# Transformer layer with forgetting attention, latent attention and squared-ReLU MLP

A Trainium2 kernel in raw Bass, and a series of changes to it. Each change is traced through the code, then its result is given.

The weights arrive as one stream of numbered units, which SyncE loads into the four slots of `raw`; ScalarE copies each unit to a float32r high half in `hl`, VectorE subtracts to get the low half, and TensorE multiplies from `hl`. The counting semaphores `unit_loaded`, `unit_hi`, `unit_split` and `unit_used` carry a unit through this ring. `make_groups` gives every weight product a range of units and a pair of PSUM banks, and `wait_for_banks` holds TensorE until the pair's previous product has been read out. ScalarE and VectorE walk the same units and take the drains, softmax steps and part of the norms from the `DUE` lists. Every order between engines comes from hand-written semaphore waits.

## The inputs

The reference program's inputs, by name, type and shape:

~~~text
x: float32 [1, 256, 2048]
attn_norm: float32 [1, 2048]
w_in: float32 [1, 2048, 8008]
fox_f_bias: float32 [1, 8]
q_norm: float32 [1, 512]
w_uq: float32 [1, 512, 1536]
kv_norm: float32 [1, 256]
w_ukv: float32 [1, 256, 2048]
w_mla_branch: float32 [1, 1024, 2048]
w_fox_branch: float32 [1, 1024, 2048]
w_out: float32 [1, 2048, 2048]
mlp_norm: float32 [1, 2048]
w_up: float32 [1, 2048, 8192]
w_down: float32 [1, 8192, 2048]
final_norm: float32 [2048]
~~~

## The kernel

This version passes the check below. Parts that the changes do not touch are left out, as marked.

~~~python
import math
from contextlib import ExitStack
import numpy as np
import concourse.bass as bass
from concourse import mybir
F32 = mybir.dt.float32
F32R = mybir.dt.float32r
ALU = mybir.AluOpType
ACT = mybir.ActivationFunctionType
AX = mybir.AxisListType
P = 128
D = 2048
T = 256
TB = T // P
CHUNK = 64
HEADS = 8
DH = 128
ROPE = 64
Q_LORA, KV_LORA = 512, 256
D_FF = 4 * D
ROPE_THETA = 10000.0
EPS = 1e-6
KT = D // P
KQ, KKV = Q_LORA // P, KV_LORA // P
OFF_CKV = Q_LORA
OFF_KR = OFF_CKV + KV_LORA
OFF_FQ = OFF_KR + ROPE
OFF_FK = OFF_FQ + HEADS * DH
OFF_FV = OFF_FK + HEADS * DH
OFF_FF = OFF_FV + HEADS * DH
OFF_G = OFF_FF + HEADS
UNIT = 1024
SLABS, COLS = 4, 256
WIDE_SLABS, WIDE = 2, 512
RING = 4
WARM_UPS = 6
MLP_PARTS = 2
FF_PART = D_FF // MLP_PARTS
FF_GROUPS = FF_PART // COLS
CHUNKS = D // WIDE
K_FF = FF_PART // P
FOX_SCALE = 1.0 / math.sqrt(DH)
MLA_SCALE = 1.0 / math.sqrt(DH + ROPE)
MASKED = -3.0e38
FF = ROPE
FEATURE, NARROW, TOKEN = "feature", "narrow", "token"
class Group:
    def __init__(self, name, g, kind, u0, units, pair):
        self.name, self.g, self.kind, self.pair = name, g, kind, pair
        self.u0, self.units, self.last = u0, units, u0 + units - 1
def make_groups():
    groups = []
    state = {"u": 0, "main": 0}
    def add(name, g, kind, units, pair=None, shares_unit=False):
        if pair is None:
            pair = 2 * state["main"]
            state["main"] ^= 1
        u0 = state["u"] - units if shares_unit else state["u"]
        groups.append(Group(name, g, kind, u0, units, pair))
        state["u"] = u0 + units
    def short(name, g, pair, shares_unit=False):
        add(name, g, FEATURE, 1, pair, shares_unit)
    add("cq", 0, FEATURE, KT // SLABS)
    add("cq", 1, FEATURE, KT // SLABS)
    add("ckv", 0, FEATURE, KT // SLABS, 4)
    add("krff", 0, NARROW, KT // SLABS // 2, 6)
    for name in ("fq", "fk"):
        for g in range(HEADS * DH // COLS):
            add(name, g, FEATURE, KT // SLABS)
    for g in range(HEADS * DH // WIDE):
        add("fv", g, TOKEN, KT // WIDE_SLABS)
    for g in range(CHUNKS):
        add("gates", g, TOKEN, KT // WIDE_SLABS)
    this, other = 2 * state["main"], 2 - 2 * state["main"]
    add("gates", 4, TOKEN, KT // WIDE_SLABS, this)
    for g, pair in enumerate((4, 6, other, 4)):
        short("uq_nope", g, pair)
    add("gates", 5, TOKEN, KT // WIDE_SLABS, this)
    short("uq_rope", 0, 6)
    short("ukv_k", 0, 4)
    short("ukv_k", 1, other, shares_unit=True)
    add("gates", 6, TOKEN, KT // WIDE_SLABS, this)
    short("uq_rope", 1, 4)
    short("ukv_k", 2, 6)
    short("ukv_k", 3, other, shares_unit=True)
    add("gates", 7, TOKEN, KT // WIDE_SLABS, this)
    add("ukv_v", 0, TOKEN, KKV // WIDE_SLABS, other)
    add("ukv_v", 1, TOKEN, KKV // WIDE_SLABS, 6)
    for name in ("y_fox", "y_mla"):
        for g in range(CHUNKS):
            add(name, g, TOKEN, HEADS // WIDE_SLABS)
    for g in range(CHUNKS):
        add("w_out", g, TOKEN, KT // WIDE_SLABS)
    for part in range(MLP_PARTS):
        for g in range(FF_GROUPS):
            add(f"up{part}", g, FEATURE, KT // SLABS)
        for g in range(CHUNKS):
            add(f"down{part}", g, TOKEN, K_FF // WIDE_SLABS)
    return groups, state["u"]
GROUPS, N_UNITS = make_groups()
BY = {(gr.name, gr.g): gr for gr in GROUPS}
# ... lines 102 to 114 left out
TURN_M = [BY["y_mla", g + 1].u0 + 1 for g in range(3)] + [BY["w_out", 0].u0 + 2]
TURN_H = [BY["w_out", g + 1].u0 + 3 for g in range(3)] + [BY["up0", 0].u0 + 1]
def make_due():
    due = [[] for _ in range(N_UNITS)]
    def after(unit, what, g):
        due[min(unit + RING, N_UNITS - 1)].append((what, g))
    for gr in GROUPS:
        middle = gr.u0 + gr.units // 2 - 1
        if gr.name in ("gates", "y_fox") and gr.g < 4:
            pair = gr.g if gr.name == "gates" else 4 + gr.g
            after(middle, "turned", pair)
            if gr.g < 3:
                after(middle, "scored", pair + 1)
        elif gr.name == "y_mla" and gr.g > 0:
            after(middle, "m turned", gr.g - 1)
        elif gr.name == "w_out":
            if gr.g == 0:
                after(TURN_M[3], "m turned", 3)
            else:
                after(middle, "h turned", gr.g - 1)
        elif gr.name == "up0" and gr.g == 0:
            after(middle, "h turned", 3)
        if gr.name == "cq":
            after(BY["ckv", 0].last - RING, "group", gr)
        else:
            after(gr.last - (gr.units == 1), "group", gr)
        if gr.name in ("gates", "y_fox") and gr.g < 4:
            after(gr.last, "mixed", pair)
        elif gr.name == "fv" and gr.g == 1:
            after(gr.last, "scored", 0)
        elif gr.name == "ukv_v" and gr.g == 1:
            after(gr.last, "scored", 4)
    return due
DUE = make_due()
assert all(TURN_M[g] == BY["y_mla", g + 1].u0 + 1 and TURN_H[g] == BY["w_out", g + 1].u0 + 3 for g in range(3))
C_IDENT = 0
C_MASK_FOX = C_IDENT + P
C_MASK_MLA = C_MASK_FOX + 3 * P
C_COS = C_MASK_MLA + 3 * P
C_SIN = C_COS + T
C_ONE = C_SIN + T
C_PART = C_ONE + 1
C_LEFT = C_PART + 2
C_RIGHT_M = C_LEFT + 2
C_RIGHT_N = C_RIGHT_M + HEADS
C_EPS = C_RIGHT_N + HEADS
C_COUNT = C_EPS + 1
G_ATTN = 0
G_Q = G_ATTN + KT
G_KV = G_Q + KQ
G_MLP = G_KV + KKV
G_FBIAS = G_MLP + KT
G_COUNT = G_FBIAS + 1
# ... lines 168 to 193 left out
def program(nc, stream, x_t, x_n, consts, gains, final_gain, out_n):
    sbuf0 = (nc.sbuf_base + 511) // 512 * 512
    kib = 1024
    def at(name, offset, *shape, dt=F32):
        return nc.alloc_sbuf_tensor_at(name, [P, *shape], dt, offset=sbuf0 + offset)
    raw = at("raw", 0, RING, UNIT)
    hl = at("hl", 16 * kib, RING, 2, UNIT, dt=F32R)
    H = 48 * kib
    o_fox = at("o_fox", H, HEADS, 2, T, dt=F32R)
    resid = at("resid", H, TB, D)
    o = H + 16 * kib
    cst = at("cst", o, C_COUNT)
    gain = at("gain", o + 8 * kib, G_COUNT)
    cols = at("cols", o + 8 * kib + 512, 4, 4)
    part = at("part", o + 9 * kib, 2, 2, T)
    zsum = at("zsum", o + 13 * kib, 2, T)
    square = at("square", o + 15 * kib, TB, WIDE)
    prob = at("prob", o + 19 * kib, 2, 3, P)
    prob_t = at("prob_t", o + 22 * kib, 2, 3, P)
    full = at("full", o + 19 * kib, 2, 2, T)
    assert C_COUNT * 4 <= 8 * kib and G_COUNT * 4 <= 512
    A = o + 25 * kib
    x_hl = at("x_hl", A, KT, 2, T, dt=F32R)
    o_mla = at("o_mla", A, HEADS, 2, T, dt=F32R)
    B = A + 32 * kib
    x_sq = at("x_sq", B, KT, T)
# ... lines 220 to 230 left out
    C = B + 32 * kib
# ... lines 232 to 248 left out
    E = C + 32 * kib
# ... lines 250 to 261 left out
    with ctx:
        sem = lambda name: ctx.enter_context(nc.semaphore(name))
        bank = ctx.enter_context(nc.psum_tensor("bank", [P, 8, 512], F32))
# ... lines 265 to 274 left out
        X_LOADED = (32, 16, 16, 16)
# ... lines 276 to 330 left out
        X_NORM, Q_NORM, KV_NORM, MLP_NORM, LAST_NORM = range(5)
        NORM_BANK = {X_NORM: 7, Q_NORM: 4, KV_NORM: 5}
# ... lines 333 to 336 left out
        FROM_X = ("cq", "ckv", "krff", "fq", "fk")
        LOW_SCALE = {"fq": FOX_SCALE, "uq_nope": MLA_SCALE, "uq_rope": MLA_SCALE}
        def slot_of(u):
            return u % RING
        def chunk(g):
            return slice(WIDE * g, WIDE * g + WIDE)
        @block.sync
        def _(sp):
# ... lines 345 to 347 left out
            for u in range(RING, N_UNITS):
                sp.wait_ge(unit_split, u - RING + 1)
                sp.dma_start(raw[:, slot_of(u)], stream[u]).then_inc(unit_loaded[slot_of(u)], 16)
                if u == BY["down1", 0].u0 + RING:
                    sp.wait_ge(unit_used, BY["down1", 0].u0)
                    sp.dma_start(gain_rows[:], final_gain.partition_broadcast(P)).then_inc(gain_rows_in, 16)
            for tb in range(TB):
# ... lines 355 to 357 left out
                sp.dma_start(out_n[:, tb, D // 2:], final[:, tb, D // 2:]).then_inc(stored, 16)
            sp.wait_ge(stored, 16 * 2 * TB)
        @block.gpsimd
        def _(pool):
# ... lines 362 to 370 left out
            for g in range(2):
# ... lines 372 to 376 left out
                nc.gpsimd.tensor_tensor(qr[:, 2 * g:2 * g + 2], qr_z[:, g], qr_swap[:, g],
                                        ALU.add).then_inc(query_rope_ready, 1)
            pool.wait_ge(unit_used, BY["y_fox", CHUNKS - 1].last + 1)
            pool.dma_start(resid[:], x_n).then_inc(resid_in, 16)
        @block.tensor
        def _(pe):
            def wait_for_banks(gr):
                had = gr.before
                if had is None:
                    return
                if gr.name == "uq_nope" and gr.g < 2:
                    pe.wait_ge(o_split, HEADS // 2)
                elif had.kind != TOKEN:
                    pe.wait_ge(summed, had.n + 1)
                elif had.name == "gates":
                    pe.wait_ge(gate_out, had.n + 1)
                elif had.name in RESID0:
                    pe.wait_ge(resid_done, RESID0[had.name] + had.g + 1)
                else:
                    pe.wait_ge(token_out, had.n + 1)
            def norm_sum(norm, tiles):
                b = NORM_BANK[norm]
                if norm == X_NORM:
                    pe.wait_ge(x_squares_added, 1)
                else:
                    pe.wait_ge(q_squares_added, norm)
                for tb in range(TB):
                    for i, tile in enumerate(tiles):
                        last = nc.tensor.matmul(bank[:, b, T + tb:T + tb + 1], tile[:, tb * P:tb * P + P],
                                                cst[:, C_ONE:C_ONE + 1], start=i == 0, stop=i == len(tiles) - 1)
                last.then_inc(squares_summed, 1)
            def spread(norm):
                pe.wait_ge(rstd_col_done, norm + 1)
                for tb in range(TB):
                    last = nc.tensor.transpose(bank[:, NORM_BANK[norm], tb * P:tb * P + P],
                                               rstd_col[:, norm, tb:tb + 1].broadcast_to([P, P]),
                                               cst[:, C_IDENT:C_IDENT + P])
                last.then_inc(rstd_spread, 1)
            def high_product(ps, slot, col, x, first):
                nc.tensor.matmul(ps, hl[:, slot, 0, col:col + P], x.rearrange("p h t -> p (h t)"),
                                 start=first, stop=False)
            def low_product(ps, slot, col, x, end):
                return nc.tensor.matmul(ps[:, T:], hl[:, slot, 1, col:col + P], x[:, 0], start=False, stop=end)
            def feature_units(gr, tile, first=0, last=None, at_tile=None, before_unit=None):
                for i in range(first, gr.units if last is None else last):
                    u = gr.u0 + i
# ... lines 423 to 434 left out
                    done.then_inc(unit_used, 1)
            def feature_group(gr, tile, **kw):
                wait_for_banks(gr)
                feature_units(gr, tile, **kw)
            def narrow_group(gr, tile):
                wait_for_banks(gr)
                for i in range(gr.units):
# ... lines 442 to 448 left out
                    done.then_inc(unit_used, 1)
            def key_groups(gr, other, tile):
                wait_for_banks(gr)
                wait_for_banks(other)
                u = gr.u0
                pe.wait_ge(unit_split, u + 1)
                for half, one in enumerate((gr, other)):
                    for k in range(KKV):
                        col = UNIT // 2 * half + COLS * k
                        for b in range(2):
                            high_product(bank[:, one.pair + b], slot_of(u), col + P * b, tile[:, k], k == 0)
                        for b in range(2):
                            done = low_product(bank[:, one.pair + b], slot_of(u), col + P * b, tile[:, k],
                                               k == KKV - 1)
                done.then_inc(unit_used, 1)
            def token_units(gr, tile, first=0, last=None, before_unit=None):
                for i in range(first, gr.units if last is None else last):
                    u = gr.u0 + i
                    pe.wait_ge(unit_split, u + 1)
                    if before_unit is not None:
                        before_unit(i)
                    for s in range(WIDE_SLABS):
                        k = WIDE_SLABS * i + s
                        end = k == WIDE_SLABS * gr.units - 1
                        high = hl[:, slot_of(u), 0, WIDE * s:WIDE * s + WIDE]
                        low = hl[:, slot_of(u), 1, WIDE * s:WIDE * s + WIDE]
                        for tb in range(TB):
                            ps, tok = bank[:, gr.pair + tb], slice(tb * P, tb * P + P)
                            nc.tensor.matmul(ps, tile[:, k, 0, tok], high, start=k == 0, stop=False)
                            nc.tensor.matmul(ps, tile[:, k, 0, tok], low, start=False, stop=False)
                            done = nc.tensor.matmul(ps, tile[:, k, 1, tok], high, start=False, stop=end)
                    done.then_inc(unit_used, 1)
            def token_group(gr, tile, **kw):
                wait_for_banks(gr)
                token_units(gr, tile, **kw)
            def scores(i, branch):
                done = i + 4 * (branch == "mla")
                if done:
                    pe.wait_ge(max_ready, done)
                if branch == "fox":
                    pe.wait_ge(bias_ready, i + 1)
                else:
                    pe.wait_ge(key_rope_ready, 1)
                    pe.wait_ge(query_rope_ready, 1 + i // 2)
                    pe.wait_ge(summed, BY["ukv_k", i].n + 1)
                for hh in range(2):
                    h = 2 * i + hh
                    for qs, ks, c0 in ((slice(0, P), slice(0, P), 0), (slice(P, T), slice(0, T), P)):
                        dst = bank[:, 4 + hh, c0:c0 + ks.stop]
                        if branch == "fox":
                            nc.tensor.matmul(dst, fq[:, h, qs], fk[:, h, ks], start=True, stop=False)
                            last = nc.tensor.matmul(dst, left[:, qs], right[:, hh, ks], start=False, stop=True)
                        else:
                            nc.tensor.matmul(dst, qn[:, h, qs], kn[:, h, ks], start=True, stop=False)
                            last = nc.tensor.matmul(dst, qr[:, i, qs], k_rope[:, hh, ks], start=False, stop=True)
                last.then_inc(scored, 1)
            def transposes(i, branch):
                done = i + 4 * (branch == "mla")
                pe.wait_ge(prob_ready, done + 1)
                if branch == "mla" and i == 0:
                    pe.wait_ge(token_out, BY["ukv_v", 1].n + 1)
                if done:
                    pe.wait_ge(o_split, done)
                for hh in range(2):
                    for piece in range(3):
                        last = nc.tensor.transpose(bank[:, 6 + hh, piece * P:piece * P + P],
                                                   prob[:, hh, piece], cst[:, C_IDENT:C_IDENT + P])
                last.then_inc(transposed, 1)
            def mix(i, branch):
                v = v_fox if branch == "fox" else v_mla
                if branch == "fox" and i == 0:
                    pe.wait_ge(token_out, BY["fv", 1].n + 1)
                pe.wait_ge(prob_t_ready, i + 4 * (branch == "mla") + 1)
                for hh in range(2):
                    cs = slice((2 * i + hh) * DH, (2 * i + hh + 1) * DH)
                    nc.tensor.matmul(bank[:, 6, hh * T:hh * T + T], v[:, 0, cs],
                                     prob_t[:, hh, 0:2].rearrange("p b q -> p (b q)"), start=True, stop=False)
                    last = nc.tensor.matmul(bank[:, 6, hh * T + P:hh * T + T], v[:, 1, cs],
                                            prob_t[:, hh, 2], start=False, stop=True)
                last.then_inc(mixed, 1)
            def attend(name, tile, branch):
                scores(0, branch)
                for i in range(4):
                    gr = BY[name, i]
                    wait_for_banks(gr)
                    token_units(gr, tile, last=gr.units // 2)
                    transposes(i, branch)
                    if i < 3:
                        scores(i + 1, branch)
                    token_units(gr, tile, first=gr.units // 2)
                    mix(i, branch)
            def turn(tile, g, pair):
                for f in range(4):
                    for tb in range(TB):
                        c0 = (f % 2) * T + tb * P
                        last = nc.tensor.transpose(bank[:, pair + f // 2, c0:c0 + P],
                                                   tile(tb, slice(P * f, P * f + P)), cst[:, C_IDENT:C_IDENT + P])
                return last
            def turn_m(g):
                pe.wait_ge(merged, g + 1)
                if g >= 2:
                    pe.wait_ge(m_split, g - 1)
                turn(lambda tb, c: gate[:, g, tb, c], g, 4 + 2 * (g % 2)).then_inc(m_turned, 1)
            def turn_h(g):
                pe.wait_ge(resid_done, RESID0["w_out"] + g + 1)
                if g < 2:
                    pe.wait_ge(m_split, CHUNKS)
                else:
                    pe.wait_ge(h_split, g - 1)
                turn(lambda tb, c: resid[:, tb, slice(WIDE * g + c.start, WIDE * g + c.stop)], g,
                     4 + 2 * (g % 2)).then_inc(h_turned, 1)
# ... lines 560 to 562 left out
            def x_ready(k):
                pe.wait_ge(x_split, k + 1)
            def x_norm(i):
                if i == 0:
                    pe.wait_ge(consts_in, 16)
                    norm_sum(X_NORM, [x_sq[:, n] for n in range(4)])
                elif i == 2:
                    spread(X_NORM)
# ... lines 571 to 577 left out
            def spread_q_kv(i):
                if i == 3:
                    spread(Q_NORM)
                    spread(KV_NORM)
            feature_group(BY["fq", 1], x_hl, before_unit=spread_q_kv)
            for g in (2, 3):
                feature_group(BY["fq", g], x_hl)
            for g in range(4):
                feature_group(BY["fk", g], x_hl)
            for g in range(2):
                token_group(BY["fv", g], x_hl)
            pe.wait_ge(scaled, BY["fk", 3].n + 1)
            attend("gates", x_hl, "fox")
            token_group(BY["gates", 4], x_hl)
            pe.wait_ge(norm_split, KQ + KKV)
            for g in range(HEADS * DH // COLS):
                feature_group(BY["uq_nope", g], cq_hl)
            for g in range(2):
                token_group(BY["gates", 5 + g], x_hl)
                feature_group(BY["uq_rope", g], cq_hl)
                key_groups(BY["ukv_k", 2 * g], BY["ukv_k", 2 * g + 1], ckv_hl)
            token_group(BY["gates", 7], x_hl)
            for g in range(2):
                token_group(BY["ukv_v", g], ckv_hl)
            attend("y_fox", o_fox, "mla")
            def mla_ready(i):
                pe.wait_ge(o_split, HEADS // 2 + i + 1)
            token_group(BY["y_mla", 0], o_mla, before_unit=mla_ready)
            for g in range(1, CHUNKS):
                gr = BY["y_mla", g]
                wait_for_banks(gr)
                token_units(gr, o_mla, last=2)
                turn_m(g - 1)
                token_units(gr, o_mla, first=2)
            def m_ready(i):
                pe.wait_ge(m_split, i // 2 + 1)
# ... lines 614 to 624 left out
            def h_ready(i):
                pe.wait_ge(h_split, i + 1)
# ... lines 627 to 637 left out
                def hidden_ready(i, base=FULL0[up]):
                    pe.wait_ge(full_split, base + i + 1)
# ... lines 640 to 642 left out
        def _(act):
            def unit_to_hi(u):
                slot = slot_of(u)
                act.wait_ge(unit_loaded[slot], (u // RING + 1) * 16)
                if u >= RING:
                    act.wait_ge(unit_used, u - RING + 1)
                nc.scalar.activation(hl[:, slot, 0], raw[:, slot], ACT.Copy).then_inc(unit_hi, 1)
            def low_half(gr):
                act.wait_ge(unit_used, gr.last + 1)
                if gr.n >= 2:
                    act.wait_ge(summed, gr.n - 1)
                n = 1 if gr.kind == NARROW else 2
                nc.scalar.activation(part[:, gr.n % 2, 0:n], bank[:, gr.pair:gr.pair + n, T:], ACT.Copy,
                                     scale=LOW_SCALE.get(gr.name, 1.0)).then_inc(low_copied, 1)
            def root(norm, sums, d):
                nc.scalar.activation(std_col[:, norm], sums, ACT.Sqrt, scale=1.0 / d,
                                     bias=cst[:, C_EPS:C_EPS + 1]).then_inc(std_done, 1)
            def norm_root(norm, d):
                act.wait_ge(squares_summed, norm + 1)
                root(norm, bank[:, NORM_BANK[norm], T:T + TB], d)
            def norm_his(norm, kt, src, dst, gcol):
                for k in range(kt):
                    if k % 2 == 0:
                        act.wait_ge(normed, NORMED0[norm] + k // 2 + 1)
                    nc.scalar.activation(dst[:, k, 0], src[:, k], ACT.Copy,
                                         scale=gain[:, gcol + k:gcol + k + 1]).then_inc(norm_hi, 1)
            def exps(i):
                act.wait_ge(max_ready, i + 1)
                for hh in range(2):
                    for q, piece in ((0, slice(0, 1)), (1, slice(1, 3))):
                        c = 2 * q + hh
                        nc.scalar.activation(prob[:, hh, piece], prob[:, hh, piece], ACT.Exp,
                                             bias=cols[:, 1, c:c + 1],
                                             accum_out=cols[:, 2, c:c + 1]).then_inc(exp_done, 1)
            def prob_t_copy(i):
                act.wait_ge(transposed, i + 1)
                nc.scalar.activation(prob_t[:], bank[:, 6:8, 0:3 * P].rearrange("p b (k q) -> p b k q", k=3),
                                     ACT.Copy).then_inc(prob_t_ready, 1)
            def out_hi(i):
                dst = o_fox if i < 4 else o_mla
                act.wait_ge(mixed, i + 1)
                h = 2 * (i % 4)
                nc.scalar.activation(dst[:, h:h + 2, 0], bank[:, 6].rearrange("p (h t) -> p h t", h=2),
                                     ACT.Copy).then_inc(o_hi, 1)
            def gate_chunk(gr):
                act.wait_ge(unit_used, gr.last + 1)
                func = ACT.Copy if gr.g < 4 else ACT.Sigmoid
                for tb in range(TB):
                    ins = nc.scalar.activation(gate[:, gr.g, tb], bank[:, gr.pair + tb], func,
                                               scale=rstd_col[:, X_NORM, tb:tb + 1])
                ins.then_inc(gate_out, 1)
                if gr.g >= 4:
                    if gr.g == 4:
                        act.wait_ge(gate_out, 4)
                    nc.scalar.activation(gate[:, gr.g - 4], gate[:, gr.g - 4], ACT.Sigmoid).then_inc(gate_done, 1)
            def hidden_hi(gr):
                n = FULL0[gr.name] + gr.g
                act.wait_ge(full_ready, n + 1)
                nc.scalar.activation(u_hl[:, 2 * gr.g:2 * gr.g + 2, 0], full[:, gr.g % 2], ACT.Copy).then_inc(full_hi, 1)
            def square_chunk(gr, norm):
                act.wait_ge(resid_done, RESID0[gr.name] + gr.g + 1)
                if norm or gr.g:
                    act.wait_ge(resid_squared, TB * (norm * CHUNKS + gr.g))
                for tb in range(TB):
                    ins = nc.scalar.activation(square[:, tb], resid[:, tb, chunk(gr.g)], ACT.Square,
                                               accum_out=chunk_sq[:, norm, tb, gr.g:gr.g + 1])
                    ins.then_inc(resid_squared, 1)
            act.dma_start(gain[:], gains).then_inc(x_loaded[0], 16)
            def before(u):
                if u == BY["ckv", 0].u0 + 2:
                    act.wait_ge(consts_in, 16)
                    norm_root(X_NORM, D)
            def after(u):
                if u < RING:
                    act.wait_ge(x_loaded[u], X_LOADED[u])
                    for i in range(4 * u, 4 * u + 4):
                        nc.scalar.activation(x_hl[:, i, 0], x_in[:, i], ACT.Copy,
                                             scale=gain[:, G_ATTN + i:G_ATTN + i + 1]).then_inc(x_hi, 1)
                    if u == 3:
                        act.dma_start(cst[:], consts).then_inc(consts_in, 16)
                elif u < 2 * RING:
                    q = u - RING
                    nc.scalar.activation(x_sq[:, 4 * q:4 * q + 4], x_in[:, 4 * q:4 * q + 4],
                                         ACT.Square).then_inc(x_squared, 1)
            def take(gr):
                if gr.name == "gates":
# ... lines 729 to 731 left out
                if gr.name == "ckv":
                    act.wait_ge(scaled, gr.n + 1)
                    nc.scalar.activation(cq_sq[:], cq_z[:], ACT.Square).then_inc(qkv_squared, 1)
                    nc.scalar.activation(ckv_sq[:], ckv_z[:], ACT.Square).then_inc(qkv_squared, 1)
                elif gr.name == "fq" and gr.g == 0:
                    norm_root(Q_NORM, Q_LORA)
# ... lines 738 to 742 left out
                elif gr.name == "fk" and gr.g == 0:
                    act.wait_ge(ff_abs, 1)
                    nc.scalar.activation(ff_c[FF:], ff_b[FF:], ACT.Exp, scale=-1.0).then_inc(ff_exp, 1)
                    act.wait_ge(ff_exp, 1)
                    nc.scalar.activation(ff_b[FF:], ff_c[FF:], ACT.Ln,
                                         bias=cst[FF:, C_ONE:C_ONE + 1]).then_inc(ff_ln, 1)
                elif gr.name == "w_out":
                    square_chunk(gr, 0)
                elif gr.name == "down1":
                    square_chunk(gr, 1)
                elif gr.name in ("up0", "up1"):
                    hidden_hi(gr)
            def m_to_hi(g):
                act.wait_ge(m_turned, g + 1)
                pair = 4 + 2 * (g % 2)
                nc.scalar.activation(m_hl[:, 4 * g:4 * g + 4, 0],
                                     bank[:, pair:pair + 2].rearrange("p b (f t) -> p (b f) t", f=2),
                                     ACT.Copy).then_inc(m_hi, 1)
            def h_to_hi(g):
                act.wait_ge(h_turned, g + 1)
                pair = 4 + 2 * (g % 2)
                for f in range(4):
                    k = 4 * g + f
                    nc.scalar.activation(hn_hl[:, k, 0], bank[:, pair + f // 2, (f % 2) * T:(f % 2) * T + T], ACT.Copy,
                                         scale=gain[:, G_MLP + k:G_MLP + k + 1]).then_inc(h_hi, 1)
            for u in range(N_UNITS):
                before(u)
                unit_to_hi(u)
                after(u)
                for what, g in DUE[u]:
# ... lines 773 to 782 left out
                    else:
                        h_to_hi(g)
            act.wait_ge(last_summed, 1)
            root(LAST_NORM, mean_col[:, 1], D)
            act.wait_ge(gained, CHUNKS // 2)
            act.wait_ge(rstd_col_done, LAST_NORM + 1)
            for tb in range(TB):
                nc.scalar.activation(final[:, tb, :D // 2], final[:, tb, :D // 2], ACT.Copy,
                                     scale=rstd_col[:, LAST_NORM, tb:tb + 1]).then_inc(final_left, 1)
        @block.vector
        def _(dve):
            steps = [0]
            def then_wait(ins):
                steps[0] += 1
                ins.then_inc(vec_step, 1)
                dve.wait_ge(vec_step, steps[0])
            def unit_to_lo(u):
                slot = slot_of(u)
                dve.wait_ge(unit_hi, u + 1)
                nc.vector.tensor_tensor(hl[:, slot, 1], raw[:, slot], hl[:, slot, 0].bitcast(F32),
                                        ALU.subtract).then_inc(unit_split, 1)
            def rstd_both(norm):
                return rstd[:, norm].unsqueeze(1).broadcast_to([P, 2, T])
            def reciprocal_rms(norm):
                dve.wait_ge(std_done, min(norm, MLP_NORM) + 1)
                nc.vector.reciprocal(rstd_col[:, norm], std_col[:, norm]).then_inc(rstd_col_done, 1)
            def take_rstd(norm):
                dve.wait_ge(rstd_spread, norm + 1)
                nc.vector.tensor_copy(rstd[:, norm], bank[:, NORM_BANK[norm], 0:T]).then_inc(rstd_ready, 1)
                dve.wait_ge(rstd_ready, norm + 1)
# ... lines 813 to 849 left out
            def swap_halves(dst, z, rows):
                for q in range(0, rows, 32):
                    ins = nc.vector.tensor_copy(dst[q:q + 32], z[q ^ 32:(q ^ 32) + 32])
                return ins
            def rotate_keys():
                r = slice(0, ROPE)
                then_wait(swap_halves(kr_swap, kr_z, ROPE))
                then_wait(nc.vector.tensor_tensor(kr_swap[r], kr_swap[r], cst[r, C_SIN:C_SIN + T], ALU.mult))
                then_wait(nc.vector.tensor_tensor(kr_z[r], kr_z[r], cst[r, C_COS:C_COS + T], ALU.mult))
                then_wait(nc.vector.tensor_tensor(k_rope[r, 0], kr_z[r], kr_swap[r], ALU.add))
                nc.vector.tensor_copy(k_rope[ROPE:, 1], k_rope[r, 0]).then_inc(key_rope_ready, 1)
            def forget_logits():
                f = slice(FF, P)
                then_wait(nc.vector.tensor_scalar(ff_a[f], kr_z[f], gain[f, G_FBIAS:G_FBIAS + 1], None, ALU.add))
                then_wait(nc.vector.scalar_tensor_tensor(ff_b[f], ff_a[f], -1.0, ff_a[f], ALU.mult, ALU.max))
                nc.vector.tensor_scalar(ff_a[f], ff_a[f], 0.0, None, ALU.min).then_inc(ff_abs, 1)
                dve.wait_ge(ff_abs, 1)
# ... lines 867 to 880 left out
            def bias_factor(i):
                f = slice(FF, P)
                if i:
                    dve.wait_ge(scored, i)
                for hh in range(2):
                    h = 2 * i + hh
                    ins = nc.vector.tensor_scalar(right[f, hh], ff_c[f], cst[f, C_RIGHT_M + h:C_RIGHT_M + h + 1],
                                                  cst[f, C_RIGHT_N + h:C_RIGHT_N + h + 1], ALU.mult, ALU.add)
                ins.then_inc(bias_ready, 1)
# ... lines 890 to 901 left out
            def normalize(i):
                dve.wait_ge(exp_done, 4 * (i + 1))
                then_wait(nc.vector.reciprocal(cols[:, 3], cols[:, 2]))
                for hh in range(2):
                    for q, piece in ((0, slice(0, 1)), (1, slice(1, 3))):
                        c = 2 * q + hh
                        ins = nc.vector.tensor_scalar(prob[:, hh, piece], prob[:, hh, piece],
                                                      cols[:, 3, c:c + 1], None, ALU.mult)
                ins.then_inc(prob_ready, 1)
            def out_lo(i):
                dst = o_fox if i < 4 else o_mla
                dve.wait_ge(o_hi, i + 1)
                h = 2 * (i % 4)
                nc.vector.tensor_tensor(dst[:, h:h + 2, 1], bank[:, 6].rearrange("p (h t) -> p h t", h=2),
                                        dst[:, h:h + 2, 0].bitcast(F32), ALU.subtract).then_inc(o_split, 1)
            def swap_queries(gr):
                dve.wait_ge(summed, gr.n + 1)
                swap_halves(qr_swap[:, gr.g], qr_z[:, gr.g], P).then_inc(qr_swapped, 1)
            def hidden(gr):
                n = FULL0[gr.name] + gr.g
                dve.wait_ge(summed, gr.n + 1)
                nc.vector.scalar_tensor_tensor(full[:, gr.g % 2], zsum[:], 0.0, zsum[:], ALU.max,
                                               ALU.mult).then_inc(full_ready, 1)
                dve.wait_ge(full_hi, n + 1)
                two = slice(2 * gr.g, 2 * gr.g + 2)
                nc.vector.tensor_tensor(u_hl[:, two, 1], full[:, gr.g % 2], u_hl[:, two, 0].bitcast(F32),
                                        ALU.subtract).then_inc(full_split, 1)
            def square_rms():
                dve.wait_ge(resid_squared, TB * CHUNKS)
                then_wait(nc.vector.tensor_reduce(mean_col[:, 0], chunk_sq[:, 0], AX.X, ALU.add))
                then_wait(nc.vector.tensor_scalar(mean_col[:, 0], mean_col[:, 0], 1.0 / D, EPS, ALU.mult, ALU.add))
                nc.vector.reciprocal(rstd_col[:, MLP_NORM], mean_col[:, 0]).then_inc(rstd_col_done, 1)
                dve.wait_ge(rstd_col_done, MLP_NORM + 1)
            def take_tokens(gr):
                dve.wait_ge(unit_used, gr.last + 1)
                both, c = bank[:, gr.pair:gr.pair + 2], chunk(gr.g)
                if gr.name == "fv":
                    for tb in range(TB):
                        ins = nc.vector.tensor_scalar(v_fox[:, tb, c], bank[:, gr.pair + tb],
                                                      rstd_col[:, X_NORM, tb:tb + 1], None, ALU.mult)
                    ins.then_inc(token_out, 1)
                elif gr.name == "ukv_v":
                    if gr.g == 0:
                        dve.wait_ge(query_rope_ready, 2)
                    nc.vector.tensor_copy(v_mla[:, :, c], both).then_inc(token_out, 1)
                elif gr.name == "y_fox":
                    dve.wait_ge(gate_done, gr.g + 1)
                    nc.vector.tensor_tensor(gate[:, CHUNKS + gr.g], gate[:, CHUNKS + gr.g], both,
                                            ALU.mult).then_inc(token_out, 1)
                elif gr.name == "y_mla":
                    nc.vector.tensor_tensor(gate[:, gr.g], gate[:, gr.g], both, ALU.mult).then_inc(token_out, 1)
                    dve.wait_ge(token_out, gr.n + 1)
                    nc.vector.tensor_tensor(gate[:, gr.g], gate[:, gr.g], gate[:, CHUNKS + gr.g],
                                            ALU.add).then_inc(merged, 1)
                elif gr.name == "w_out":
                    if gr.g == 0:
                        dve.wait_ge(resid_in, 16)
                    nc.vector.tensor_tensor(resid[:, :, c], resid[:, :, c], both, ALU.add).then_inc(resid_done, 1)
                    dve.wait_ge(resid_done, RESID0[gr.name] + gr.g + 1)
                else:
                    for tb in range(TB):
                        ins = nc.vector.scalar_tensor_tensor(resid[:, tb, c], bank[:, gr.pair + tb],
                                                             rstd_col[:, MLP_NORM, tb:tb + 1], resid[:, tb, c],
                                                             ALU.mult, ALU.add)
                    ins.then_inc(resid_done, 1)
                    if gr.name == "down1" and gr.g < CHUNKS // 2:
                        if gr.g == 0:
                            dve.wait_ge(gain_rows_in, 16)
                        dve.wait_ge(resid_done, RESID0[gr.name] + gr.g + 1)
                        nc.vector.tensor_tensor(final[:, :, c], resid[:, :, c],
                                                gain_rows[:, c].unsqueeze(1).broadcast_to([P, TB, WIDE]),
                                                ALU.mult).then_inc(gained, 1)
            def m_to_lo(g):
                pair = 4 + 2 * (g % 2)
                dve.wait_ge(m_hi, g + 1)
                nc.vector.tensor_tensor(m_hl[:, 4 * g:4 * g + 4, 1],
                                        bank[:, pair:pair + 2].rearrange("p b (f t) -> p (b f) t", f=2),
                                        m_hl[:, 4 * g:4 * g + 4, 0].bitcast(F32), ALU.subtract).then_inc(m_split, 1)
            def h_to_lo(g):
                pair = 4 + 2 * (g % 2)
                for f in range(4):
                    k = 4 * g + f
                    if f % 2 == 0:
                        dve.wait_ge(h_hi, k + 2)
                    ins = nc.vector.scalar_tensor_tensor(
                        hn_hl[:, k, 1], bank[:, pair + f // 2, (f % 2) * T:(f % 2) * T + T],
                        gain[:, G_MLP + k:G_MLP + k + 1], hn_hl[:, k, 0].bitcast(F32), ALU.mult, ALU.subtract)
                ins.then_inc(h_split, 1)
            def before(u):
                if u == BY["ckv", 0].u0 + 2:
                    reciprocal_rms(X_NORM)
            def after(u):
                if u < RING:
                    for i in range(4 * u, 4 * u + 4):
                        dve.wait_ge(x_hi, i + 1)
                        nc.vector.scalar_tensor_tensor(
                            x_hl[:, i, 1], x_in[:, i], gain[:, G_ATTN + i:G_ATTN + i + 1],
                            x_hl[:, i, 0].bitcast(F32), ALU.mult, ALU.subtract).then_inc(x_split, 1)
                elif u == 6:
                    dve.wait_ge(x_squared, 2)
                    then_wait(nc.vector.tensor_tensor(x_sq[:, 0:4], x_sq[:, 0:4], x_sq[:, 4:8], ALU.add))
                elif u == 7:
                    dve.wait_ge(x_squared, 3)
                    then_wait(nc.vector.tensor_tensor(x_sq[:, 0:4], x_sq[:, 0:4], x_sq[:, 8:12], ALU.add))
                elif u == 8:
                    dve.wait_ge(x_squared, 4)
                    nc.vector.tensor_tensor(x_sq[:, 0:4], x_sq[:, 0:4], x_sq[:, 12:16],
                                            ALU.add).then_inc(x_squares_added, 1)
# ... lines 1010 to 1041 left out
            for u in range(N_UNITS):
# ... lines 1043 to 1045 left out
                for what, g in DUE[u]:
# ... lines 1047 to 1055 left out
                    elif what == "h turned":
                        h_to_lo(g)
            dve.wait_ge(resid_squared, 2 * TB * CHUNKS)
            nc.vector.tensor_reduce(mean_col[:, 1], chunk_sq[:, 1], AX.X, ALU.add).then_inc(last_summed, 1)
            reciprocal_rms(LAST_NORM)
# ... lines 1061 to 1090 left out
def kernel(x, attn_norm, w_in, fox_f_bias, q_norm, w_uq, kv_norm, w_ukv,
# ... lines 1092 to 1108 left out
    aps = [nc.dram_tensor(k, v.shape, F32, kind="ExternalInput").ap() for k, v in arrays.items()]
    out_n = nc.dram_tensor("out_n", (P, TB, D), F32, kind="ExternalOutput").ap()
# ... lines 1111 to 1115 left out
~~~

## The check

Each version is built for the chip and then run in the instruction-level simulator with its race detector on. The run must end, and the outputs must be finite and agree with the reference within bounds. A version can fail by a data race (a PSUM bank conflict among them), a semaphore race, a deadlock, NaN or inf, wrong values, a read of memory that it has not written, or a refusal by the build. The simulator fills memory that was never written with NaN and refuses most reads of bytes that still belong to an earlier tile.

## Change 1, to the kernel above

~~~diff
--- before.py
+++ after.py
@@ -981,8 +981,7 @@
                 pair = 4 + 2 * (g % 2)
                 for f in range(4):
                     k = 4 * g + f
-                    if f % 2 == 0:
-                        dve.wait_ge(h_hi, k + 2)
+                    dve.wait_ge(h_hi, k + 1)
                     ins = nc.vector.scalar_tensor_tensor(
                         hn_hl[:, k, 1], bank[:, pair + f // 2, (f % 2) * T:(f % 2) * T + T],
                         gain[:, G_MLP + k:G_MLP + k + 1], hn_hl[:, k, 0].bitcast(F32), ALU.mult, ALU.subtract)
~~~

The change makes `h_to_lo` wait on `h_hi` before each of its four subtractions, for `k + 1`, instead of before every second one, for `k + 2`. Two things are to be checked: whether `hn_hl[:, k, 0]` is complete when the subtraction for `k` reads it, and whether ScalarE and VectorE never access the same bank `pair + f // 2` at the same time.

`h_to_hi` issues four ScalarE activations for each `g`, one per `k = 4 * g + f`. Each writes `hn_hl[:, k, 0]` and ends in `.then_inc(h_hi, 1)`. ScalarE's queue is strict FIFO and the increments come in the order of `k`, so a count of `k + 1` means that activation `k` has finished. The operand of subtraction `k` is complete.

Both engines also read PSUM, at `bank[:, pair + f // 2, (f % 2) * T:(f % 2) * T + T]`. With `T = 256` fp32 columns, `f = 0` and `f = 1` are the two halves of one 2 KiB bank, which for `g = 0` is bank 4. At count 1 VectorE may read columns 0 to 255 of bank 4, while ScalarE goes on to `f = 1` and reads columns 256 to 511 of the same bank.

No wait stands between these two reads. The Trainium skill's page "PSUM — Partial Sum Buffer" counts reads by two engines in one bank and quadrant as a collision, disjoint columns included, and the colliding readers mostly get wrong data.

Verdict: it fails with a data race.

Result: the version failed with a data race.

~~~text
PsumBankConflict: PSUM bank conflict (core 0): DVE READ(bank) and the earlier Activation READ(bank) both use PSUM bank 4, partitions 0-31, and nothing orders them: the earlier instruction is Activation instruction #317 and engine DVE is only synchronized with Activation instructions through #316. Two engines may not access one 2048-byte PSUM bank within the same 32-partition quadrant at the same time, reads included and whether or not their bytes overlap (here partitions 0-127 on Activation and 0-127 on DVE): the bank is one single-ported RAM per partition and the hardware does not arbitrate. On trn2 the NEFF runs to completion and NRT reports TRAINIUM_NC_ERROR_TYPE_PSUM_COLLISION (NRT_EXEC_COMPLETED_WITH_ERR, code 1004), a colliding read can return corrupted data and a colliding Activation or DVE write is mostly dropped; measured for every pairing of a PE write, an Activation read or write and a DVE read or write in one block, clean across quadrants and across banks. Order the two with a semaphore wait, or put them on different banks. (neuron-cc's scheduler fences such pairs, in a pass concourse does not run; Tile serializes the accesses to each PSUM bank.)
[cut]
~~~

## Change 2, to the kernel above

~~~diff
--- before.py
+++ after.py
@@ -516,8 +516,8 @@
                 last.then_inc(transposed, 1)
             def mix(i, branch):
                 v = v_fox if branch == "fox" else v_mla
-                if branch == "fox" and i == 0:
-                    pe.wait_ge(token_out, BY["fv", 1].n + 1)
+                if i == 0:
+                    pe.wait_ge(token_out, BY["fv" if branch == "fox" else "ukv_v", 1].n + 1)
                 pe.wait_ge(prob_t_ready, i + 4 * (branch == "mla") + 1)
                 for hh in range(2):
                     cs = slice((2 * i + hh) * DH, (2 * i + hh + 1) * DH)
@@ -590,15 +590,19 @@
             attend("gates", x_hl, "fox")
             token_group(BY["gates", 4], x_hl)
             pe.wait_ge(norm_split, KQ + KKV)
-            for g in range(HEADS * DH // COLS):
+            for g in (0, 1):
                 feature_group(BY["uq_nope", g], cq_hl)
-            for g in range(2):
-                token_group(BY["gates", 5 + g], x_hl)
+            token_group(BY["gates", 5], x_hl)
+            for g in (2, 3):
+                feature_group(BY["uq_nope", g], cq_hl)
+            token_group(BY["gates", 6], x_hl)
+            for g in (0, 1):
                 feature_group(BY["uq_rope", g], cq_hl)
-                key_groups(BY["ukv_k", 2 * g], BY["ukv_k", 2 * g + 1], ckv_hl)
             token_group(BY["gates", 7], x_hl)
+            key_groups(BY["ukv_k", 0], BY["ukv_k", 1], ckv_hl)
             for g in range(2):
                 token_group(BY["ukv_v", g], ckv_hl)
+            key_groups(BY["ukv_k", 2], BY["ukv_k", 3], ckv_hl)
             attend("y_fox", o_fox, "mla")
             def mla_ready(i):
                 pe.wait_ge(o_split, HEADS // 2 + i + 1)
~~~

The change reorders the `uq_nope`, `uq_rope`, `gates`, `ukv_k` and `ukv_v` calls on TensorE and adds a `token_out` wait for `ukv_v` to `mix`. Two things are to be checked: whether TensorE takes the units in the order in which `make_groups` numbers them, and whether `v_mla` is fully written before the first `mix` of the `mla` branch reads it.

In `make_groups` a `gates` group has 16 / 2 = 8 units. `uq_nope` takes units 102 to 105, `gates` 5 106 to 113, `ukv_k` 0 and 1 share 115, `ukv_k` 2 and 3 share 125, `gates` 7 takes 126 to 133, `ukv_v` 134 and 135. TensorE now goes 102, 103, 106 to 113, 104, 105, 116 to 123, 114, 124, 126 to 133, 115. `unit_used` only counts units.

For `v_mla`, `transposes` and `mix` both wait for the `token_out` count of `ukv_v` 1. Its copy waits for `unit_used` 136, reached after unit 125, behind 134 and 135. That place holds.

After unit 133 the count is 134 - 2 = 132, as 115 and 125 are missing. TensorE then reads unit 115 in slot 115 % 4 = 3 of `hl`. ScalarE's `unit_to_hi(135)` writes slot 3 and awaits 135 - 4 + 1 = 132, already met, so read and write are unordered. Unit 104 earlier finds unit 112's weights in slot 0; that shows only in the outputs, so the race comes first.

Verdict: it fails with a data race.

Result: the version failed with a data race.

~~~text
RaceCondition: Single-core race (core 0)
WRITE(hl_50) without proper synchronization with prior op READ(hl_50) which is PE instruction #1889, but this WRITE is only synchronized with PE instructions through #1888.
Prior Instruction I-3146 :  PE Matmult wait:S[unit_split]>=116 out=[dt.float32@bank_set+2048:[[4096, 128], [1, 512]]] in=[dt.float32r@ckv_hl_93_set:[[1024, 128], [1, 512]], dt.float32r@hl_50_set+6144:[[8192, 128], [1, 128]]] start_tensor_calc=True stop_tensor_calc=False tile_size=(128, 128) tile_position=(0, 0) 
Current Instruction I-8740 : ACT Activation wait:S[unit_used]>=132 out=[dt.float32r@hl_50_set+6144:[[8192, 128], [1, 1024]]] in=[dt.float32@raw_49_set+3072:[[4096, 128], [1, 1024]], 0, 1, 0] func=ActivationFunctionType.Copy  update:S[unit_hi]++1
~~~

## Change 3, to the kernel above

~~~diff
--- before.py
+++ after.py
@@ -50,7 +50,7 @@
         self.u0, self.units, self.last = u0, units, u0 + units - 1
 def make_groups():
     groups = []
-    state = {"u": 0, "main": 0}
+    state = {"u": 0, "main": 0, "short": 0}
     def add(name, g, kind, units, pair=None, shares_unit=False):
         if pair is None:
             pair = 2 * state["main"]
@@ -58,8 +58,9 @@
         u0 = state["u"] - units if shares_unit else state["u"]
         groups.append(Group(name, g, kind, u0, units, pair))
         state["u"] = u0 + units
-    def short(name, g, pair, shares_unit=False):
-        add(name, g, FEATURE, 1, pair, shares_unit)
+    def short(name, g, shares_unit=False):
+        add(name, g, FEATURE, 1, 4 + 2 * state["short"], shares_unit)
+        state["short"] ^= 1
     add("cq", 0, FEATURE, KT // SLABS)
     add("cq", 1, FEATURE, KT // SLABS)
     add("ckv", 0, FEATURE, KT // SLABS, 4)
@@ -69,23 +70,23 @@
             add(name, g, FEATURE, KT // SLABS)
     for g in range(HEADS * DH // WIDE):
         add("fv", g, TOKEN, KT // WIDE_SLABS)
-    for g in range(CHUNKS):
+    for g in range(2 * CHUNKS):
         add("gates", g, TOKEN, KT // WIDE_SLABS)
-    this, other = 2 * state["main"], 2 - 2 * state["main"]
-    add("gates", 4, TOKEN, KT // WIDE_SLABS, this)
-    for g, pair in enumerate((4, 6, other, 4)):
-        short("uq_nope", g, pair)
-    add("gates", 5, TOKEN, KT // WIDE_SLABS, this)
-    short("uq_rope", 0, 6)
-    short("ukv_k", 0, 4)
-    short("ukv_k", 1, other, shares_unit=True)
-    add("gates", 6, TOKEN, KT // WIDE_SLABS, this)
-    short("uq_rope", 1, 4)
-    short("ukv_k", 2, 6)
-    short("ukv_k", 3, other, shares_unit=True)
-    add("gates", 7, TOKEN, KT // WIDE_SLABS, this)
-    add("ukv_v", 0, TOKEN, KKV // WIDE_SLABS, other)
-    add("ukv_v", 1, TOKEN, KKV // WIDE_SLABS, 6)
+        if g == 4:
+            short("uq_nope", 0)
+            short("uq_nope", 1)
+        elif g == 5:
+            short("uq_nope", 2)
+            short("uq_nope", 3)
+        elif g == 6:
+            short("uq_rope", 0)
+            short("uq_rope", 1)
+    short("ukv_k", 0)
+    short("ukv_k", 1, shares_unit=True)
+    for g in range(HEADS * DH // WIDE):
+        add("ukv_v", g, TOKEN, KKV // WIDE_SLABS)
+    short("ukv_k", 2)
+    short("ukv_k", 3, shares_unit=True)
     for name in ("y_fox", "y_mla"):
         for g in range(CHUNKS):
             add(name, g, TOKEN, HEADS // WIDE_SLABS)
@@ -142,7 +143,7 @@
             after(gr.last, "mixed", pair)
         elif gr.name == "fv" and gr.g == 1:
             after(gr.last, "scored", 0)
-        elif gr.name == "ukv_v" and gr.g == 1:
+        elif gr.name == "ukv_k" and gr.g == 3:
             after(gr.last, "scored", 4)
     return due
 DUE = make_due()
@@ -207,7 +208,7 @@
     cols = at("cols", o + 8 * kib + 512, 4, 4)
     part = at("part", o + 9 * kib, 2, 2, T)
     zsum = at("zsum", o + 13 * kib, 2, T)
-    square = at("square", o + 15 * kib, TB, WIDE)
+    square = at("square", o + 15 * kib, WIDE)
     prob = at("prob", o + 19 * kib, 2, 3, P)
     prob_t = at("prob_t", o + 22 * kib, 2, 3, P)
     full = at("full", o + 19 * kib, 2, 2, T)
@@ -390,8 +391,6 @@
                     pe.wait_ge(summed, had.n + 1)
                 elif had.name == "gates":
                     pe.wait_ge(gate_out, had.n + 1)
-                elif had.name in RESID0:
-                    pe.wait_ge(resid_done, RESID0[had.name] + had.g + 1)
                 else:
                     pe.wait_ge(token_out, had.n + 1)
             def norm_sum(norm, tiles):
@@ -505,8 +504,6 @@
             def transposes(i, branch):
                 done = i + 4 * (branch == "mla")
                 pe.wait_ge(prob_ready, done + 1)
-                if branch == "mla" and i == 0:
-                    pe.wait_ge(token_out, BY["ukv_v", 1].n + 1)
                 if done:
                     pe.wait_ge(o_split, done)
                 for hh in range(2):
@@ -516,8 +513,8 @@
                 last.then_inc(transposed, 1)
             def mix(i, branch):
                 v = v_fox if branch == "fox" else v_mla
-                if branch == "fox" and i == 0:
-                    pe.wait_ge(token_out, BY["fv", 1].n + 1)
+                if i == 0:
+                    pe.wait_ge(token_out, BY["fv" if branch == "fox" else "ukv_v", 1].n + 1)
                 pe.wait_ge(prob_t_ready, i + 4 * (branch == "mla") + 1)
                 for hh in range(2):
                     cs = slice((2 * i + hh) * DH, (2 * i + hh + 1) * DH)
@@ -590,15 +587,19 @@
             attend("gates", x_hl, "fox")
             token_group(BY["gates", 4], x_hl)
             pe.wait_ge(norm_split, KQ + KKV)
-            for g in range(HEADS * DH // COLS):
+            for g in (0, 1):
                 feature_group(BY["uq_nope", g], cq_hl)
-            for g in range(2):
-                token_group(BY["gates", 5 + g], x_hl)
+            token_group(BY["gates", 5], x_hl)
+            for g in (2, 3):
+                feature_group(BY["uq_nope", g], cq_hl)
+            token_group(BY["gates", 6], x_hl)
+            for g in (0, 1):
                 feature_group(BY["uq_rope", g], cq_hl)
-                key_groups(BY["ukv_k", 2 * g], BY["ukv_k", 2 * g + 1], ckv_hl)
             token_group(BY["gates", 7], x_hl)
+            key_groups(BY["ukv_k", 0], BY["ukv_k", 1], ckv_hl)
             for g in range(2):
                 token_group(BY["ukv_v", g], ckv_hl)
+            key_groups(BY["ukv_k", 2], BY["ukv_k", 3], ckv_hl)
             attend("y_fox", o_fox, "mla")
             def mla_ready(i):
                 pe.wait_ge(o_split, HEADS // 2 + i + 1)
@@ -701,10 +702,8 @@
                 nc.scalar.activation(u_hl[:, 2 * gr.g:2 * gr.g + 2, 0], full[:, gr.g % 2], ACT.Copy).then_inc(full_hi, 1)
             def square_chunk(gr, norm):
                 act.wait_ge(resid_done, RESID0[gr.name] + gr.g + 1)
-                if norm or gr.g:
-                    act.wait_ge(resid_squared, TB * (norm * CHUNKS + gr.g))
                 for tb in range(TB):
-                    ins = nc.scalar.activation(square[:, tb], resid[:, tb, chunk(gr.g)], ACT.Square,
+                    ins = nc.scalar.activation(square[:], resid[:, tb, chunk(gr.g)], ACT.Square,
                                                accum_out=chunk_sq[:, norm, tb, gr.g:gr.g + 1])
                     ins.then_inc(resid_squared, 1)
             act.dma_start(gain[:], gains).then_inc(x_loaded[0], 16)
@@ -981,8 +980,7 @@
                 pair = 4 + 2 * (g % 2)
                 for f in range(4):
                     k = 4 * g + f
-                    if f % 2 == 0:
-                        dve.wait_ge(h_hi, k + 2)
+                    dve.wait_ge(h_hi, k + 1)
                     ins = nc.vector.scalar_tensor_tensor(
                         hn_hl[:, k, 1], bank[:, pair + f // 2, (f % 2) * T:(f % 2) * T + T],
                         gain[:, G_MLP + k:G_MLP + k + 1], hn_hl[:, k, 0].bitcast(F32), ALU.mult, ALU.subtract)
~~~

The change reorders the short groups, alternates them between pairs 4 and 6, shrinks `square`, and alters waits in `wait_for_banks`, `transposes`, `mix`, `square_chunk` and `h_to_lo`. Two things are to be checked: whether banks 4 and 5 have been read out for `ukv_k` 2 before `scores(0, "mla")` writes them, and whether `token_out` reaches every count that `wait_for_banks` now awaits.

`short` now alternates pairs 4 and 6 over ten calls, so `ukv_k` 0 and `ukv_k` 2 both get banks 4 and 5. The last `key_groups` call fills them with `ukv_k` 2, and TensorE goes straight on to `scores(0, branch)` in `attend`, which writes `bank[:, 4 + hh, c0:c0 + ks.stop]`, again banks 4 and 5.

On ScalarE, `low_half` for `ukv_k` 2 reads `bank[:, gr.pair:gr.pair + n, T:]` once `unit_used` covers that group. Before its matmuls `scores` awaits `max_ready` 4, `key_rope_ready` 1, `query_rope_ready` 1 and `summed` for `BY["ukv_k", i].n + 1` with `i` = 0. That count names `ukv_k` 0, not `ukv_k` 2. So the score matmuls and ScalarE's read share bank 4 unordered, and the key product can be overwritten unread.

`token_out` gets 2 + 2 + 4 + 4 = 12 increments, from `fv`, `ukv_v`, `y_fox` and `y_mla`; `w_out` increments `resid_done`. The wait for a `w_out` group's banks is therefore a second fault. It is first taken at `w_out` 2, which TensorE issues long after these scores.

Verdict: it fails with a data race.

Result: the version failed with a data race.

~~~text
PsumBankConflict: PSUM bank conflict (core 0): Activation READ(bank) and the earlier PE WRITE(bank) both use PSUM bank 4, partitions 0-31, and nothing orders them: the earlier instruction is PE instruction #1948 and engine Activation is only synchronized with PE instructions through #1944. Two engines may not access one 2048-byte PSUM bank within the same 32-partition quadrant at the same time, reads included and whether or not their bytes overlap (here partitions 0-127 on PE and 0-127 on Activation): the bank is one single-ported RAM per partition and the hardware does not arbitrate. On trn2 the NEFF runs to completion and NRT reports TRAINIUM_NC_ERROR_TYPE_PSUM_COLLISION (NRT_EXEC_COMPLETED_WITH_ERR, code 1004), a colliding read can return corrupted data and a colliding Activation or DVE write is mostly dropped; measured for every pairing of a PE write, an Activation read or write and a DVE read or write in one block, clean across quadrants and across banks. Order the two with a semaphore wait, or put them on different banks. (neuron-cc's scheduler fences such pairs, in a pass concourse does not run; Tile serializes the accesses to each PSUM bank.)
[cut]
~~~

## Change 4, to the kernel above

~~~diff
--- before.py
+++ after.py
@@ -750,6 +750,8 @@
                     square_chunk(gr, 0)
                 elif gr.name == "down1":
                     square_chunk(gr, 1)
+                    if gr.g == 0:
+                        nc.scalar.activation(std_col[:, MLP_NORM, 0:1], cst[:, C_EPS:C_EPS + 1], ACT.Sqrt)
                 elif gr.name in ("up0", "up1"):
                     hidden_hi(gr)
             def m_to_hi(g):
~~~

The change adds a one-column `ACT.Sqrt` activation from `cst` into `std_col[:, MLP_NORM, 0:1]` after `square_chunk` for `down1` group 0, without a semaphore increment. Two things are to be checked: whether no other instruction needs or concurrently touches the bytes of `std_col[:, MLP_NORM, 0:1]`, and whether the `std_done` counts awaited in `reciprocal_rms` still stand for the roots they name.

`root` writes `std_col[:, norm]`. `norm_root` calls it through `NORM_BANK`, whose keys are `X_NORM`, `Q_NORM` and `KV_NORM`, and the end of ScalarE's program calls `root(LAST_NORM, mean_col[:, 1], D)`, entry 4. The MLP norm goes through `square_rms`, which takes the reciprocal from `mean_col[:, 0]` straight into `rstd_col[:, MLP_NORM]`. Entry 3 of `std_col` is thus spare, and the new write is disjoint from entry 4. Its input `cst` was awaited on ScalarE by `act.wait_ge(consts_in, 16)` at unit 8 + 2 = 10, and the root of `EPS` is finite.

`root` ends in `.then_inc(std_done, 1)`; the new line increments nothing. `reciprocal_rms` awaits `min(norm, MLP_NORM) + 1`: 1, 2 and 3 for the first three norms and 4 for `LAST_NORM`, so the fourth increment is still that of the last root.

The extra `Sqrt` can switch the activation table between `Square` and `Copy`. The Trainium skill's page "ScalarE: Activation LUTs" states that the compiler back end puts a load before every activation needing one, so later activations keep their values.

Verdict: it passes the check.

Result: the version passed the check.
